# A change to a kernel

A Trainium2 kernel in Tile. Each change is traced through the code before it is run; then its result is given, and at the end why.

## The inputs

From the reference program:

~~~python
D_MODEL = 1024
BATCH = 1
SEQ = 256
DEPTH = 1
GRID_W = 64
CTX_LEN = 256
RET_HEADS = 8
RET_QK_DIM = 64
RET_V_DIM = 128
RET_QK_WIDTH = RET_HEADS * RET_QK_DIM
RET_V_WIDTH = RET_HEADS * RET_V_DIM
CHUNK = 128
ROPE_BASE = 10000.0
FOURIER_GROUPS = 4
FOURIER_GROUP_DIM = 128
FOURIER_WIDTH = FOURIER_GROUPS * FOURIER_GROUP_DIM
Q_OFF = 0
K_OFF = Q_OFF + RET_QK_WIDTH
V_OFF = K_OFF + RET_QK_WIDTH
G_OFF = V_OFF + RET_V_WIDTH
F_OFF = G_OFF + RET_V_WIDTH
IN_COLS = F_OFF + FOURIER_WIDTH
N_BRANCHES = 2
FFN_DIM = 2816
CONV_W = 3
N_MOD = 6
EPS = 1e-6
CHUNK_2 = 64
RMS_EPS = 1e-6
RW_HEADS = 8
RW_HEAD_DIM = 64
RW_WIDTH = RW_HEADS * RW_HEAD_DIM
RW_DECAY_LORA = 64
RW_AAA_LORA = 64
RW_GATE_LORA = 128
RW_GN_EPS = 64e-5
ML_HEADS = 4
ML_HEAD_DIM = 128
ML_WIDTH = ML_HEADS * ML_HEAD_DIM
ML_CONV = 4
ML_NORM_EPS = 1e-5
N_BRANCH = 2
PEER_HEADS = 8
PEER_KEYS = 128
PEER_EXPERTS = PEER_KEYS * PEER_KEYS
PEER_QDIM = 256
PEER_HALF = PEER_QDIM // 2
PEER_TOPK = 16
def setup_inputs(seed=0):
    out = dict(first_inputs(seed))
    for name, value in second_inputs(seed + 1).items():
        if name != "x":
            out[name + "_2"] = value
    return out
def setup_inputs(seed=0):
    import zlib
    import numpy as np
    out = dict(_drawn_inputs(seed))
    spreads = {}
    factors = {'b_mod': 2.731,
     'b_branch_gate': 36.556,
     'conv_b': 6.423,
     'norm1_g_2': 2.767,
     'rw_a0_2': 3.164,
     'rw_k_k_2': 64.0,
     'rw_k_a_2': 4.749,
     'rw_gn_w_2': 41.584,
     'rw_gn_b_2': 41.92,
     'ml_conv_q_b_2': 59.304,
     'ml_conv_k_b_2': 63.312,
     'ml_b_i_2': 64.0,
     'ml_norm_w_2': 39.84,
     'gate_b_2': 7.488,
     'norm2_g_2': 25.536,
     'final_g_2': 7.718}
    for name, (base, spread) in spreads.items():
        noise = np.random.default_rng([zlib.crc32(name.encode()), seed]).standard_normal(out[name].shape)
        drawn = base * np.exp(spread * noise) if base else spread * noise
        out[name] = __import__('jax').numpy.asarray(drawn.astype(out[name].dtype))
    for name, factor in factors.items():
        out[name] = (out[name] * factor).astype(out[name].dtype)
    return out
~~~

## The kernel

This version passes the check below. Parts that the changes do not touch are left out, as marked.

~~~python
import math
from contextlib import ExitStack
import numpy as np
import concourse.bass as bass
import concourse.tile as tile
from concourse import mybir
from concourse._compat import with_exitstack
F32 = mybir.dt.float32
F32R = mybir.dt.float32r
BF16 = mybir.dt.bfloat16
U32 = mybir.dt.uint32
AF = mybir.ActivationFunctionType
ALU = mybir.AluOpType
AX = mybir.AxisListType
PSUM = bass.MemoryType.PSUM
P = 128
T = 256
D = 1024
KT = D // P
NB = T // P
RH = 8
FFN = 2816
NUP = 11
TOPK = 16
PH = 8
# ... lines 26 to 31 left out
def _blob(parts):
# ... lines 33 to 40 left out
    return np.ascontiguousarray(np.concatenate(arrs, axis=1)), cols
def _consts1():
# ... lines 43 to 45 left out
    row = (t // 64).astype(np.float32)
    col = (t % 64).astype(np.float32)
    ang = np.concatenate([row[:, None] * inv, col[:, None] * inv], axis=-1).astype(np.float32)
# ... lines 49 to 57 left out
    dl = np.concatenate([np.cos(al)[:, :129], np.sin(al)[:, 1:128]], axis=1) / 16.0
    ad = 2 * np.pi * np.outer(p, p) / P
    dd = np.concatenate([np.cos(ad), -np.sin(ad), np.sin(ad)], axis=1) / math.sqrt(P)
    global _DFT
    _DFT = np.ascontiguousarray(np.concatenate([dl[:P], dl[P:], dd], axis=1).astype(np.float32))
# ... lines 63 to 68 left out
def _consts2():
    p = np.arange(P)
    t = np.arange(T)
    same = (p[:, None] // 64) == (p[None, :] // 64)
    strict = same & (p[:, None] < p[None, :])
    incl = same & (p[:, None] <= p[None, :])
    lev = []
# ... lines 76 to 81 stand in the diff
    hst = np.zeros((8, 4, P))
    for tl in range(4):
        hst[2 * tl + p // 64, tl, p] = 1
    sel4 = np.zeros((4, 4, P))
    for h in range(4):
        sel4[h, h, :] = 1
    fsel = np.zeros((8, 4))
    for h in range(4):
        fsel[4 + h, h] = 1
# ... lines 91 to 98 stand in the diff
    ]
def _cols(v):
    return np.asarray(v).reshape(-1, P).T
def _vec1(i):
    lk = np.arange(P)[:, None] + P * np.arange(2)[None, :]
    parts = [
        ("bmod", _cols(i["b_mod"][0])), ("n1w", _cols(i["norm1_w"][0])), ("n2w", _cols(i["norm2_w"][0])),
        ("fnw", _cols(i["final_norm_w"])), ("bbg", _cols(i["b_branch_gate"][0])),
        ("cw", np.stack([_cols(i["conv_w"][0, j]) for j in range(3)], axis=1)),
# ... lines 108 to 110 left out
        ("cv", np.stack([_cols(i["c"][0]), _cols(i["c_ctx"])], axis=2)),
        ("wl", np.stack([255 - lk, lk], axis=1)),
    ]
    return parts
def _vec2(i):
    g = lambda n: i[n + "_2"][0]
    parts = [
# ... lines 118 to 120 left out
        ("cqw", np.stack([_cols(g("ml_conv_q_w")[j]) for j in range(4)], axis=1)), ("cqb", _cols(g("ml_conv_q_b"))),
        ("ckw", np.stack([_cols(g("ml_conv_k_w")[j]) for j in range(4)], axis=1)), ("ckb", _cols(g("ml_conv_k_b"))),
# ... lines 123 to 129 left out
def _layout(i):
# ... lines 131 to 134 left out
    io = np.ascontiguousarray(np.stack([np.eye(P), np.ones((P, P)), np.ones((P, P)), np.tile(np.arange(P), (P, 1))], axis=1).astype(np.float32))
    ft = lambda x: np.ascontiguousarray(x.T.reshape(KT, P, T).transpose(1, 0, 2))
    wup = i["w_up"][0]
    wup = np.concatenate([np.concatenate([wup[:, j * 256:(j + 1) * 256], wup[:, FFN + j * 256:FFN + (j + 1) * 256]], axis=1)
                          for j in range(NUP)], axis=1)
    w2 = i["w_in_2"][0]
    a = {
        "xt": ft(i["x"][0]), "ct": ft(i["ctx"][0]),
        "vec1": v1, "con1": k1, "cv2": v2, "io": io, "dft": _DFT,
        "lora": np.ascontiguousarray(np.concatenate(
            [np.concatenate([i["rw_w_up_2"][0], i["rw_a_up_2"][0]], axis=0), i["rw_g_up_2"][0]], axis=1)),
# ... lines 146 to 155 left out
        "uv": np.ascontiguousarray(np.concatenate([i["peer_u_2"][0], i["peer_v_2"][0]], axis=1)),
# ... lines 157 to 160 left out
def pulls(work, n):
    def f():
        for _ in range(n):
            next(work, None)
    return f
class _Slots:
    def __init__(self, classes):
        self.classes = sorted(classes)
        self.pool = {c: pool for c, _, pool in classes}
        self.free_ = {c: [f"s{c}_{i}" for i in range(n)] for c, n, _ in classes}
        self.at = {}
    def __call__(self, shape, name, dt=F32):
        n = int(np.prod(shape[1:])) * 4
        c = next(c for c, *_ in self.classes if c >= n)
        tag = self.free_[c].pop(0)
        t = self.pool[c].tile(shape, dt, tag=tag, name=name)
        self.at[name] = (c, tag)
        return t
    def free(self, *names):
        for n in names:
            c, tag = self.at.pop(n)
            self.free_[c].append(tag)
class _Builder:
# ... lines 184 to 189 left out
        if self.dbg is not None and name in self.dbg:
            self.nc.sync.dma_start(self.dbg[name], ap)
    def ps(self, name, dt=F32):
        return self.pp.tile([P, 512], dt, tag="b", name=name, bufs=4)
    def psd(self, name):
        return self.pp.tile([P, 512], F32, tag="d", name=name, bufs=4)
    def tmp(self, shape, name, dt=F32):
        n = int(np.prod(shape[1:]))
        tag, bufs = next(x[1:] for x in ((64, "t0", 8), (256, "t1", 6), (512, "t2", 4)) if x[0] >= n)
        return self.tp.tile(shape, dt, tag=tag, name=name, bufs=bufs)
    def split(self, src, h, l):
        self.nc.scalar.copy(h, src)
# ... lines 202 to 213 left out
    def mm_b(self, ps, w, xs, k0, kts, c0, start, stop, n=P):
        nc, (xh, xl), (wh, wl) = self.nc, xs, w
        for k in range(kts):
            s, e = start and k == 0, stop and k == kts - 1
            p, q = wh[:, k, c0:c0 + n], wl[:, k, c0:c0 + n]
            nc.tensor.matmul(ps, p, xh[:, k0 + k, :], start=s, stop=False, skip_group_check=True)
            nc.tensor.matmul(ps, p, xl[:, k0 + k, :], start=False, stop=False, skip_group_check=True)
            nc.tensor.matmul(ps, q, xh[:, k0 + k, :], start=False, stop=e, skip_group_check=True)
# ... lines 222 to 229 left out
    def lin(self, src, kts, n, bs=(), as_=(), beside=None):
        for _ in self.lin_units(src, kts, n, bs, as_, beside):
            pass
    def lin_units(self, src, kts, n, bs=(), as_=(), beside=None):
        pb = [[self.psd("psb").rearrange("p (a t) -> p a t", a=2) for _ in range(n // 256)] for _ in bs]
        pa = [[self.psd("psa") for _ in range(NB)] for _ in as_]
        st = min(1024 // n, kts)
        for k0 in range(0, kts, st):
            w = self.ahead.pop(0) if self.ahead or src is None else self.weights(src[:, k0:k0 + st], n, st)
            if beside is not None:
                beside()
            s, e = k0 == 0, k0 + st == kts
            for (x, _), pl in zip(bs, pb):
                for i in range(n // P):
                    self.mm_b(pl[i // 2][:, i % 2], w, x, k0, st, i * P, s and i % 2 == 0, e)
            for (x, _), pl in zip(as_, pa):
                for b in range(NB):
                    self.mm_a(pl[b][:, :n], w, x, k0, st, b, n, s, e)
            yield
        for (_, f), pl in zip(bs, pb):
            for i, ps in enumerate(pl):
                f(ps, 2 * i)
        for (_, f), pl in zip(as_, pa):
            for b, ps in enumerate(pl):
                f(ps[:, :n], b)
    def squares(self, xt, last=0, warm=False):
        nc = self.nc
        self.pss = self.ps("pss") if self.busy else self.psd("pss")
        for k in range(KT):
            sq = self.tmp([P, T], "sq")
# ... lines 260 to 268 left out
    def rstd(self, xt, sums=None):
# ... lines 270 to 272 left out
        for _ in sums:
            pass
        ps = self.pss
        r = self.tmp([P, T], "rstd")
# ... lines 277 to 279 left out
    def rstd2(self, xt, w, r):
        nc = self.nc
        ps = self.psd("pss")
        for k in range(KT):
            sq = self.tmp([P, T], "sq")
# ... lines 285 to 288 left out
        q = self.tmp([P, T], "rstd")
        nc.scalar.activation(q, ps[:, :T], AF.Sqrt, bias=self.eps2, scale=1.0 / D)
        nc.vector.reciprocal(q, q)
        ps = self.psd("psrr").rearrange("p (a t) -> p a t", a=2)
        for i in range(2):
            nc.tensor.matmul(ps[:, i], self.ident[:, 64 * i:64 * i + 1].to_broadcast([P, P]), q, start=True, stop=True)
        nc.scalar.copy(r, ps)
    def norming(self, xt, r, mul, add, h, l):
        nc = self.nc
        for k in range(KT):
            t = self.tmp([P, T], "nt")
# ... lines 300 to 327 left out
    def rope(self, dst, scale):
        nc = self.nc
        def consume(ps, n0):
            s = self.tmp([P, 2, T], "rs")
# ... lines 332 to 335 left out
            u = self.tmp([P, 2, T], "ru")
            nc.vector.tensor_mul(u, pr, self.C1("sin")[:, None, :].to_broadcast([P, 2, T]))
            d = dst[:, n0:n0 + 2]
            nc.vector.tensor_mul(d, s, self.C1("cos")[:, None, :].to_broadcast([P, 2, T]))
            nc.vector.tensor_add(d, d, u)
        return consume
    def block1(self, xt):
        nc, tc, a, S = self.nc, self.tc, self.a, self.S
        V = self.V1
        xct = S([P, KT, T], "xct")
        ident, ones = self.ident, self.ones
# ... lines 347 to 357 left out
        def mod_first(j):
            ps = self.ps("psm")
            for k0 in range(0, KT, 2):
                wh, wl = self.weights(a["wmod"][j][:, k0:k0 + 2])
                for k in range(2):
                    s, e = k0 + k == 0, k0 + k == KT - 1
                    nc.tensor.matmul(ps[:4], cs2[:, k0 + k], wh[:, k], start=s, stop=e, skip_group_check=True)
                    nc.tensor.matmul(ps[:2], cs2[:, k0 + k, :2], wl[:, k], start=False, stop=e, skip_group_check=True)
                if k0 + 2 < KT:
                    yield
            row = self.tmp([4, 512], "mrow")
            nc.scalar.copy(row, ps[:4])
            pt = self.ps("pst").rearrange("p (n c) -> p n c", c=4)
            for n in range(4):
                nc.tensor.transpose(pt[:, n, :], row[:, n * P:(n + 1) * P], ident[:4, :4])
            js = slice(4 * j, 4 * j + 4)
            t = self.tmp([P, 4, 2], "mt")
            nc.vector.tensor_add(t, pt[:, :4, :2], V("bmod")[:, js, None].to_broadcast([P, 4, 2]))
# ... lines 376 to 378 left out
        def mod_rest():
# ... lines 380 to 399 left out
            S.free("macc0", "macc1")
# ... lines 401 to 403 left out
        def scales(j):
            js = slice(4 * j, 4 * j + 4)
            for i, m in enumerate((mod, modc)):
# ... lines 407 to 412 left out
        for i, (p, d) in enumerate((("dfp", "dfr"), ("dbp", "dbr"))):
# ... lines 414 to 427 left out
        nc.sync.dma_start(xt, a["xt"])
        r = self.rstd(xt)
        first = mod_first(2)
        pulls(first, 4)()
        scales(0)
        hc = tuple(S([P, KT, T], "hc" + i, F32R) for i in "hl")
# ... lines 434 to 439 stand in the diff
        gf = self.lin_units(a["win"][6], KT, 512, as_=[(hx, fcopy)])
        second = mod_first(1), mod_first(3)
        work = {"s": soon, "m": second[0], "n": second[1], "q": gq, "f": gf}
        for i in START:
            if i == "x":
                nc.sync.dma_start(xct, a["ct"])
# ... lines 446 to 451 left out
            elif i == "l":
                self.C1 = C = self.blob(a["con1"], self.v1c[1], "con1", "blob", self.wid)
# ... lines 454 to 456 left out
        kt = S([P, 4, T], "kt")
        kw = S([P, 2, 2, 512], "kw")
        def kctx(ps, b):
            ps = ps.rearrange("p (h d) -> p h d", h=8)
            for i in range(2):
                nc.vector.tensor_mul(kw[:, i, b].rearrange("p (h d) -> p h d", h=8), ps,
                                     wctx[:, i, b, :, None].to_broadcast([P, 8, 64]))
# ... lines 464 to 468 left out
        self.lin(a["win"][1], KT, 512, bs=[(hx, self.rope(kt, 1.0))], as_=[(hc, kctx)], beside=pulls(late, 2))
        S.free("xct")
        v = S([P, 2, D], "v")
        vc = S([P, 2, D], "vc")
        for j in range(2):
            def copy_to(dst, j=j):
                def f(ps, b):
                    nc.scalar.copy(dst[:, b, j * 512:(j + 1) * 512], ps)
# ... lines 477 to 490 stand in the diff
        self.dump("kt", kt)
        self.dump("st", st)
# ... lines 493 to 499 stand in the diff
                    nc.scalar.activation(qd[:, i], C(n), AF.Exp, scale=lgp[:, i, h // 2:h // 2 + 1])
                    nc.vector.tensor_mul(qd[:, i], qd[:, i], qt[:, h // 2])
            e = self.tmp([P, 384], "toe")
            nc.vector.tensor_scalar(e, C("toepb"), lgr[:, 1, h:h + 1], None, op0=ALU.mult)
            nc.vector.scalar_tensor_tensor(e, C("toepa"), lgr[:, 0, h:h + 1], e, op0=ALU.mult, op1=ALU.add)
            nc.scalar.activation(e, e, AF.Exp)
            nc.vector.tensor_add(e[:, 128:256], e[:, 128:256], ident)
# ... lines 507 to 513 stand in the diff
                q = po[:, b * P:(b + 1) * P]
# ... lines 515 to 527 stand in the diff
                nc.scalar.activation(gs[:, b, j * 512:(j + 1) * 512], ps, AF.Silu)
            self.lin(a["win"][4 + j], KT, 512, as_=[(hx, silu)], beside=beside)
        gr = S([P, KT, T], "gr")
        gf = S([P, KT, T], "gf")
        for j in range(4):
            def gates(ps, n0, j=j):
                for i in range(2):
                    n = 4 * j + n0 + i
                    nc.scalar.activation((gr if n < 8 else gf)[:, n % 8], ps[:, i], AF.Sigmoid, bias=V("bbg")[:, n:n + 1])
            self.lin(a["wbg"][j], KT, 512, bs=[(hx, gates)], beside=beside)
        foh = S([P, 4, T], "foh", F32R)
        fol = S([P, 4, T], "fol", F32R)
        dl = self.tmp([P, 2, T], "dl")
        nc.gpsimd.dma_start(dl, a["dft"][:, :512].rearrange("p (b t) -> p b t", b=2))
        dd = self.tmp([P, 3, P], "dd")
        nc.gpsimd.dma_start(dd, a["dft"][:, 512:].rearrange("p (a e) -> p a e", a=3))
        for g in range(4):
# ... lines 545 to 547 left out
            s = self.tmp([P, 2, T], "fs")
            nc.scalar.copy(s[:, 0], ps[:, :T])
            nc.vector.tensor_copy(s[:, 1, :127], ps[:, 127:0:-1])
            nc.vector.tensor_copy(s[:, 1, 127:254], ps[:, 255:128:-1])
            pz = self.ps("psz")
            for i, (w, x) in enumerate(((0, s[:, 0, :129]), (0, s[:, 1, :127]), (1, s[:, 0, 129:]), (2, s[:, 1, 127:254]))):
                o0, o1 = ((0, 129), (129, 256), (1, 128), (129, 256))[i]
# ... lines 555 to 561 stand in the diff
        for b in range(2):
            for h in range(RH):
                hs = slice(h * P, (h + 1) * P)
                nc.vector.tensor_scalar(o[:, b, hs], o[:, b, hs], stat[:, b, h, 0:1], rs[:, b, h:h + 1],
                                        op0=ALU.subtract, op1=ALU.mult)
            nc.vector.tensor_mul(o[:, b], o[:, b], gs[:, b])
        roh, rol = (self.hp.tile([P, KT, T], F32R, tag=i, name="ro" + i) for i in "hl")
        for b in range(2):
            for q in range(2):
                pt = self.ps("pstr").rearrange("p (a t) -> p a t", a=4)
                for i in range(4):
                    nc.tensor.transpose(pt[:, i], o[:, b, (4 * q + i) * P:(4 * q + i + 1) * P], ident)
                self.split(pt, roh[:, 4 * q:4 * q + 4, b * P:(b + 1) * P], rol[:, 4 * q:4 * q + 4, b * P:(b + 1) * P])
        S.free("gs", "o")
        mh, ml = self.merge(beside, gr, gf, (a["wro"], KT, (roh, rol)), (a["wfo"], 4, (foh, fol)))
        S.free("foh", "fol", "gr", "gf")
        sums = self.squares(xt, last=3, warm=True)
        def half():
            yield beside()
            yield beside()
            for _ in range(2):
                for _ in range(2):
                    next(sums)
                yield beside()
        half = pulls(half(), 1)
        for j in range(2):
# ... lines 588 to 591 left out
            self.lin(a["wo"][j], KT, 512, bs=[((mh, ml), yout)], beside=half if j else beside)
        S.free("mh", "ml")
        self.dump("x1", xt)
        for _ in rest:
# ... lines 596 to 601 left out
        acc = [self.ps("acc").rearrange("p (a t) -> p a t", a=2) for _ in range(4)]
        def down(j, fh, fl):
# ... lines 604 to 608 left out
            S.free("fh%d" % j, "fl%d" % j)
# ... lines 610 to 612 left out
        nc.vector.tensor_copy(sc[:, :, 1], f2[:, :, None].to_broadcast([P, KT, 64]))
        late = []
        for j in range(NUP):
            act = {}
            def conv(ps, n0, j=j):
                cv = self.tmp([P, 2, T], "cv")
# ... lines 619 to 624 left out
            self.lin(a["wup"][j], KT, 512, bs=[(h2, conv)], beside=None if j else pulls(soon, 2))
# ... lines 626 to 639 left out
    def merge(self, beside, gr, gf, one, two):
        nc, S = self.nc, self.S
        for j in range(2):
# ... lines 643 to 645 left out
            self.lin(two[0][j], two[1], 512, bs=[(two[2], first)], beside=beside)
# ... lines 647 to 649 left out
        for j in range(2):
# ... lines 651 to 655 left out
            self.lin(one[0][j], one[1], 512, bs=[(x, second)], beside=beside)
        return mh, ml
    def block2(self, xt, C, V):
        nc, tc, a, S = self.nc, self.tc, self.a, self.S
# ... lines 660 to 664 left out
        r = self.tmp([P, 2, T], "rstd2")
# ... lines 666 to 673 left out
        chain = self.chain(hx, soon, xt, r, C, V)
# ... lines 675 to 678 left out
        def vcopy(ps, b):
            nc.scalar.copy(va[:, b, :, :P], ps.rearrange("p (h d) -> p h d", h=4))
# ... lines 681 to 696 left out
        for n, m in BESIDE:
            w, bs, as_ = lins[n]
            self.lin(w, KT, 512, bs=bs, as_=as_, beside=pulls(chain, m))
        while self.yr is None:
            next(chain)
        def last():
            for _ in chain:
# ... lines 704 to 706 left out
        S.free("yrh", "yrl", "ymh", "yml", "gr", "gf")
# ... lines 708 to 716 left out
        for j in range(2):
# ... lines 718 to 720 left out
            self.lin(a["wo2"][j], KT, 512, bs=[((mh, ml), yout)], beside=pulls(work, 1) if j else None)
        for i in range(4):
            self.ahead.append(self.weights(a["wqa"][i // 2][:, 4 * (i % 2):4 * (i % 2) + 4], 256, 4))
        for _ in work:
            pass
        S.free("mh", "ml")
        self.dump("x4", xt)
    def chain(self, hx, soon, xt, r, C, V):
        heads = self.mlstm(C, V)
        for i, _ in enumerate(self.rwkv(hx, soon, xt, r, C, V)):
            yield
            if i == GATES:
                self.ml_gates(hx, C, V)
# ... lines 734 to 737 left out
    def rwkv(self, hx, soon, xt, r, C, V):
        nc, tc, a, S = self.nc, self.tc, self.a, self.S
        ident, rp = self.ident, self.cp
        omu = rp.tile([P, 14], F32, name="omu")
        nc.vector.tensor_scalar(omu, V("mu"), -1.0, 1.0, op0=ALU.mult, op1=ALU.add)
        def shift(dst, m0, by=None):
            def consume(ps, n0):
                if by is not None:
                    u = self.tmp([P, 2, T], "zu")
                    nc.vector.tensor_mul(u, ps, by[:, None, :].to_broadcast([P, 2, T]))
# ... lines 748 to 753 left out
        zl = self.tmp([P, 2, T], "zl")
        raw, work = self.raw
        both = r[:, 1]
        def ahead():
            pulls(work, 4)()
            yield
            for _ in work:
                pass
            self.rstd2(xt, self.sc, r)
            S.free("sc")
            yield
            for _ in range(3):
                pulls(soon, 2)()
                yield
            for _ in soon:
# ... lines 769 to 771 left out
        self.lin(a["wlo"][0], KT, 256, bs=[(raw, shift(zl, 12, both))], beside=beside)
        self.early()
        zk = S([P, 4, T], "zk")
        self.lin(a["wrw"][1], KT, 512, bs=[(raw, shift(zk, 4, both))], beside=beside)
        S.free("rawh", "rawl")
# ... lines 777 to 782 left out
        first = self.rwkv_first(zl, zk, z, C, V)
        self.lin(a["wrw"][0], KT, 512, bs=[(hx, shift(zr, 0))], beside=pulls(first, 1))
        self.lin(a["wrw"][2], KT, 512, bs=[(hx, shift(zv, 8))], beside=pulls(first, 1))
        for _ in first:
            pass
        lw, at, gt, kk, nr = (z[n] for n in ("lw", "at", "gt", "kk", "nr"))
        yield
        kr = S([P, 4, 2, 2, P], "kr")
        bz = [S([P, 4, 4, 64], "bz%d" % b) for b in range(2)]
        bon, vs = at, lw
# ... lines 793 to 796 left out
        half = lambda x: x.rearrange("p (c t) -> p c t", c=2)
        for n in range(4):
            c = math.exp(-0.5)
            cl = self.tmp([P, T], "cl")
            nc.vector.tensor_tensor_scan(cl, C("reset"), lw[:, n], 0.0, op0=ALU.mult, op1=ALU.add)
            pm = self.tmp([P, T], "pm")
            nc.vector.tensor_sub(pm, cl, lw[:, n])
            nc.scalar.activation(pm, pm, AF.Exp, scale=-c)
            pd = self.tmp([P, T], "pd")
            nc.scalar.activation(pd, cl, AF.Exp, scale=-c)
            nc.scalar.activation(cl, cl, AF.Exp, scale=c)
            nc.scalar.copy(pend[:, n], pd.rearrange("p (c t) -> p c t", c=4)[:, :, 63])
            ps = self.ps("psn")
            nc.tensor.matmul(ps[:, :T], C("hst")[:, n], nr, start=True, stop=True)
            nc.vector.tensor_mul(kk[:, n], kk[:, n], ps[:, :T])
            nc.vector.tensor_mul(kr[:, n, :, 0], sp(kk[:, n]), sp(pm))
            nc.vector.tensor_mul(kr[:, n, :, 1], sp(zr[:, n]), sp(pd))
            bt = self.tmp([P, T], "bt")
            nc.vector.tensor_mul(bt, kk[:, n], at[:, n])
            for b in range(2):
                bs = slice(b * P, (b + 1) * P)
                nc.vector.tensor_mul(bz[b][:, n, ::3], half(bt[:, bs]), half(cl[:, bs]))
            nc.scalar.activation(at[:, n], at[:, n], AF.Identity, bias=oka[:, n:n + 1], scale=V("ka")[:, n:n + 1])
            nc.vector.tensor_mul(zk[:, n], zk[:, n], at[:, n])
            sq = self.tmp([P, T], "sqb")
            nc.vector.scalar_tensor_tensor(sq, zr[:, n], V("rk")[:, n:n + 1], zk[:, n], op0=ALU.mult, op1=ALU.mult)
            ps = self.ps("psbo")
            nc.tensor.matmul(ps[:, :T], C("bones"), sq, start=True, stop=True)
            nc.vector.tensor_mul(bon[:, n], ps[:, :T], zv[:, n])
            for b in range(2):
                bs = slice(b * P, (b + 1) * P)
                nc.vector.tensor_mul(bz[b][:, n, 1:3], half(zk[:, n, bs]), half(cl[:, bs]))
                for c in range(2):
                    nc.scalar.copy(vs[:, n, b * P + c * 64:b * P + c * 64 + 64], zv[:, n, b * P + 64 - c * 64:b * P + P - c * 64])
            yield
        S.free("kkn", "zr", "zk", "zv")
        zs = [self.cp.tile([P, 4, 64], F32, name="zs%d" % i) for i in range(4)]
        nc.vector.memset(zs[0], 0.0)
        yt = S([P, 4, T], "yt")
        mts = [S([P, 4, 4, P], "mt%d" % i) for i in range(2)]
# ... lines 837 to 842 stand in the diff
            for name in (("z0", "z1", "v", "q"), ("z0", "v", "q"))[b]:
                d = S([P, 4, P], "tm" + name)
                ps = self.ps("pstm").rearrange("p (a t) -> p a t", a=4)
                for n in range(4):
                    src = {"z0": bz[b][:, n, :2].rearrange("p a t -> p (a t)"), "z1": bz[b][:, n, 2:].rearrange("p a t -> p (a t)"),
                           "v": vs[:, n, bs], "q": kr[:, n, b, 0]}[name]
                    nc.tensor.transpose(ps[:, n], src, ident)
# ... lines 850 to 857 stand in the diff
                    ps = self.ps("psmt").rearrange("p (h c a t) -> p h c a t", h=2, c=2, a=2)
                    for x in range(2):
                        n = 2 * g + x
                        for c in range(2):
                            nc.tensor.matmul(ps[:, x, c], bz[b][rows, n, 2 * c:2 * c + 2].rearrange("p a t -> p (a t)"),
                                             kr[rows, n, b, :, c * 64:c * 64 + 64], start=True, stop=True)
                    for c in range(2):
                        for k in range(2):
                            r0 = 64 * (c ^ k)
                            src = slice(r0, r0 + 64)
                            nc.vector.tensor_mul(mts[g][src, i::2, 2 * k:2 * k + 2, c * 64:c * 64 + 64], ps[src, :, c],
                                                 C("rwmask")[src, None, :, r0:r0 + 64].to_broadcast([64, 2, 2, 64]))
# ... lines 870 to 898 stand in the diff
            ktt = S([P, 4, P], "ktt")
            u = S([P, 512], "u")
            uv = S([P, 512], "uv")
            ps = self.ps("psk").rearrange("p (n t) -> p n t", n=4)
# ... lines 903 to 916 stand in the diff
                ch = 2 * b + half
                tr = slice(64 * half, 64 * half + 64)
                if ch == 0:
                    nc.vector.tensor_copy(u[tr], uv[tr])
                else:
                    split2 = lambda x: x.rearrange("p (n a d) -> p a n d", n=4, a=2)
                    for i in range(2):
                        ps = self.ps("psu").rearrange("p (n d) -> p n d", n=8)
                        rows = slice(64 * i, 64 * i + 64)
                        for n in range(4):
                            nc.tensor.matmul(ps[tr, n], ktt[rows, n, tr], zs[ch][rows, n], start=True, stop=True)
                        nc.vector.tensor_sub(split2(u)[tr, i], split2(uv)[tr, i], ps[tr, :4])
                if ch < 3:
                    z = zs[ch + 1]
                    for i, (y, tx) in enumerate(((tm["v"], slice(64 - 64 * half, P - 64 * half)), (u, tr))):
                        ps = self.ps("psz2").rearrange("p (n d) -> p n d", n=8)
                        for h in range(RH):
                            rows = slice(64 * (h % 2), 64 * (h % 2) + 64)
                            hs = slice(h * 64, (h + 1) * 64)
                            nc.tensor.matmul(ps[rows, h // 2], tm["z%d" % half][tx, hs], y[tx, hs], start=True, stop=True)
# ... lines 937 to 955 stand in the diff
        for n in range(4):
            y = yt[:, n]
            ps = self.ps("psgn")
            nc.tensor.matmul(ps[:, :T], C("bones"), y, start=True, stop=True)
            nc.vector.scalar_tensor_tensor(y, ps[:, :T], -1.0 / 64, y, op0=ALU.mult, op1=ALU.add)
            sq = self.tmp([P, T], "sqg")
            nc.scalar.activation(sq, y, AF.Square)
            nc.tensor.matmul(pv[:8, :T], C("hs")[:, n], sq, start=n == 0, stop=n == 3)
            if n % 2:
                yield
        rs = self.tmp([8, T], "rsg")
        nc.scalar.activation(rs, pv[:8, :T], AF.Sqrt, bias=self.eps_gn[:8], scale=1.0 / 64)
        nc.vector.reciprocal(rs, rs)
        for n in range(4):
            y = yt[:, n]
            ps = self.ps("psgn")
            nc.tensor.matmul(ps[:, :T], C("hst")[:, n], rs, start=True, stop=True)
# ... lines 973 to 978 left out
        self.dump("yrw", yt)
        S.free("yt", "at", "grw")
        self.yr = yrh, yrl
    def rwkv_first(self, zl, zk, z, C, V):
        nc, a, S = self.nc, self.a, self.S
# ... lines 984 to 987 left out
        lw = S([P, 4, T], "lw")
        at = S([P, 4, T], "at")
        gt = S([P, 4, T], "grw")
        for n in range(4):
            cs = slice(n * P, (n + 1) * P)
            ps = self.ps("psl")
            nc.tensor.matmul(ps[:, :T], lora[:64, cs], zl[:64, 0], start=True, stop=True)
            nc.scalar.activation(lw[:, n], ps[:, :T], AF.Sigmoid, bias=V("w0")[:, n:n + 1])
# ... lines 996 to 1000 left out
            nc.scalar.copy(gt[:, n], ps[:, :T])
# ... lines 1002 to 1005 left out
        for n in range(4):
            nc.vector.tensor_scalar(kk[:, n], zk[:, n], V("kk")[:, n:n + 1], None, op0=ALU.mult)
            sq = self.tmp([P, T], "sqk")
            nc.scalar.activation(sq, kk[:, n], AF.Square)
            nc.tensor.matmul(pn[:8, :T], C("hs")[:, n], sq, start=n == 0, stop=n == 3)
# ... lines 1011 to 1015 left out
        z.update(lw=lw, at=at, gt=gt, kk=kk, nr=nr)
        yield
    def ml_gates(self, hx, C, V):
        nc, a = self.nc, self.a
        ident, mp = self.ident, self.cp
        ps = self.ps("psi")
        self.mm_b(ps[:8, :T], self.weights(a["wif"][0], 8, KT), hx, 0, KT, 0, True, True, 8)
        zi = self.tmp([8, T], "zi")
        nc.scalar.copy(zi, ps[:8, :T])
        pf = self.ps("psfg")
        nc.tensor.matmul(pf[:4, :T], C("fsel"), zi, start=True, stop=True)
        fg = self.tmp([4, T], "fgate")
        nc.vector.tensor_scalar(fg, pf[:4, :T], V("bf"), None, op0=ALU.add)
        ea = self.tmp([4, T], "ea")
# ... lines 1030 to 1033 left out
        bc = self.tmp([4, T], "bc")
        nc.vector.tensor_tensor_scan(bc, self.onesrow[:4], fg, 0.0, op0=ALU.mult, op1=ALU.add)
        gr = self.tmp([4, T], "grr")
# ... lines 1037 to 1039 left out
        mm = self.tmp([4, T], "mm")
        nc.vector.tensor_add(mm, bc, rho)
        gc = mp.tile([P, 2, 2, 4], F32, name="gc")
        ps = self.ps("psgc").rearrange("p (a c) -> p a c", c=4)
        for i, s in enumerate((gr, mm)):
            for b in range(2):
                nc.tensor.transpose(ps[:, 2 * i + b, :], s[:, b * P:(b + 1) * P], ident[:4, :4])
# ... lines 1047 to 1064 left out
    def mlstm(self, C, V):
        nc, tc, a, S = self.nc, self.tc, self.a, self.S
        ident, mp = self.ident, self.cp
        qt, kt, og, va, rho, gc = self.pre["mq"], self.pre["mk"], self.pre["og"], self.va, self.rho, self.gc
# ... lines 1069 to 1071 left out
        for h in range(4):
            pr = self.ps("psrho")
            nc.tensor.matmul(pr[:, :T], C("sel4")[:, h], rho, start=True, stop=True)
            pts = []
            for s in range(2):
                t0 = s * P
                n = T - t0
                e = self.tmp([P, T], "me")
                nc.vector.tensor_scalar(e[:, :n], pr[:, t0:T], gc[:, 0, s, h:h + 1], 0.0, op0=ALU.subtract, op1=ALU.max)
                nc.scalar.activation(e[:, :n], e[:, :n], AF.Exp, scale=-1.0)
                nc.vector.tensor_mul(e[:, :P], e[:, :P], C("causal"))
                ps = self.ps("psms")
                nc.tensor.matmul(ps[:, :n], kt[:, h, t0:t0 + P], qt[:, h, t0:], start=True, stop=True)
                pt = self.tmp([P, T], "mpt")
                nc.vector.tensor_mul(pt[:, :n], ps[:, :n], e[:, :n])
                pts.append(pt)
            for b in range(2):
# ... lines 1089 to 1092 left out
                bs = self.tmp([P, 6], "mbs")
                nc.vector.bn_stats(bs, po[:, :P])
                nc.vector.bn_aggr(stat[:, b, h], bs)
                nc.scalar.copy(num[:, b, h], po[:, :P])
            yield
        S.free("mq", "mk")
    def mlstm_end(self, V):
        nc, S, ident, mp = self.nc, self.S, self.ident, self.cp
# ... lines 1101 to 1104 left out
        for h in (1, 3):
            hs = slice(h - 1, h + 1)
            d, r = den[:, :, hs], vr[:, :, hs]
            nc.vector.tensor_max(d, d, gc[:, 1, :, hs])
            nc.vector.reciprocal(d, d)
            nc.vector.tensor_mul(r, stat[:, :, hs, 1], d)
# ... lines 1111 to 1114 left out
            for g in (h - 1, h):
# ... lines 1116 to 1118 left out
                for b in range(2):
                    nc.tensor.transpose(ps[:, b * P:(b + 1) * P], num[:, b, g], ident)
# ... lines 1121 to 1123 left out
        S.free("num")
        self.dump("yml", og)
        S.free("og")
        self.ym = ymh, yml
    def first_queries(self, xt):
        nc = self.nc
        self.acc = [[self.ps("acc") for _ in range(2)] for _ in range(NB)]
# ... lines 1131 to 1133 left out
        for h in range(2):
            q = qs[:, 4 * h:4 * h + 4].rearrange("p (i b) t -> p i (b t)", i=2)
            def cq(ps, n0):
                nc.scalar.copy(q, ps)
            self.lin(self.a["wqa"][h], KT, 256, bs=[(self.scaled, cq)])
            for b in range(NB):
# ... lines 1140 to 1143 left out
                nc.scalar.copy(s, ps[:, :2])
# ... lines 1145 to 1147 left out
            for b in range(NB):
                for k in range(KT):
                    nc.tensor.matmul(self.acc[b][k // 4][:, k % 4 * P:(k % 4 + 1) * P], xt[:, k, b * P:(b + 1) * P], self.ident,
                                     start=k % 4 == 0, stop=False, skip_group_check=True)
# ... lines 1152 to 1155 left out
    def topk(self, s, b, h0, nh):
# ... lines 1157 to 1170 left out
        nc.scalar.copy(sf, si)
# ... lines 1172 to 1174 left out
        for h in range(nh):
            nc.vector.tensor_add(cd[:, h], sv[:, 2 * h, :, None].to_broadcast([P, TOPK, TOPK]),
                                 sv[:, 2 * h + 1, None, :].to_broadcast([P, TOPK, TOPK]))
# ... lines 1178 to 1185 left out
        for w in range(2):
            oh = self.k2([P, nh, TOPK, TOPK], "oh", BF16)
            for h in range(nh):
                nc.vector.tensor_tensor(oh[:, h], pf[:, w, h, :, None].to_broadcast([P, TOPK, TOPK]),
                                        self.iota[:, None, :TOPK].to_broadcast([P, TOPK, TOPK]), op=ALU.is_equal)
                nc.vector.tensor_mul(oh[:, h], oh[:, h], sf[:, 2 * h + w, None, :].to_broadcast([P, TOPK, TOPK]))
            nc.vector.tensor_reduce(key[:, w], oh, axis=AX.X, op=ALU.add)
            if w == 0:
                yield
        hs = slice(h0, h0 + nh)
        ins = nc.vector.scalar_tensor_tensor(self.rows[b][:, hs], key[:, 0], float(P), key[:, 1], op0=ALU.mult, op1=ALU.add)
# ... lines 1197 to 1209 left out
    def experts(self):
        nc, a, kp, bp = self.nc, self.a, self.kp, self.bp
        ident, acc = self.ident, self.acc
        self.rows = [bp.tile([P, PH, TOPK], U32, name="rows%d" % b) for b in range(NB)]
# ... lines 1214 to 1216 left out
        n2 = bp.tile([P, 2 * D], F32, tag="uv", name="n2", bufs=RING)[:, :D]
# ... lines 1218 to 1273 left out
        tiles = {}
# ... lines 1275 to 1282 left out
            tiles[w] = t = bp.tile([P, 2 * D], F32, tag="uv", name="uv", bufs=RING)
# ... lines 1284 to 1302 left out
        def advance(j, i=None):
            st = streams[j]
# ... lines 1305 to 1354 left out
def tile_blocks(ctx, tc, a, v1c, v2c, out, dbg=None):
# ... lines 1356 to 1368 left out
    k.ident, k.ones, k.onesrow = io[:, 0], io[:, 1], io[:, 1:3].rearrange("p a t -> p (a t)")
# ... lines 1370 to 1372 left out
    with ExitStack() as c0:
        k.cp = c0.enter_context(tc.tile_pool(name="cb", bufs=1))
        pools = [c0.enter_context(tc.tile_pool(name=n, bufs=1)) for n in ("sb", "sa")]
        k.S = _Slots([(2048, 7, pools[1]), (4096, 12, held), (8192, 6, pools[0])])
# ... lines 1377 to 1382 left out
        C = V = k.blob(a["cv2"], v2c, "cv2", "blob", wid, nc.gpsimd)
        k.block2(xt, C, V)
        k.first_queries(xt)
    with ExitStack() as c1:
        k.bp = c1.enter_context(tc.tile_pool(name="w", bufs=1, reuse_waits="tile"))
# ... lines 1388 to 1401 left out
~~~

## The check

Each version is built for the chip and then run in the instruction-level simulator with its race detector on. The run must end, and the outputs must be finite and agree with the reference within bounds. A version can fail by a data race, a semaphore race, a deadlock, NaN or inf, wrong values, a read of memory that it has not written, or a refusal by the build. The simulator fills memory that was never written with NaN and refuses most reads of bytes that still belong to an earlier tile. Tile gives a tile its slot at its first write; tiles of one tag take their slots in the order in which the code first writes them, while other ready work may be reordered; a deadlock over slots is found when the kernel is built. The race detector takes semaphore waits and drains, with what follows from them, as order. Queue order serves between TensorE's matmuls and transposes, except in the row-tile case below; on another engine it does not order a compute instruction's write after an earlier compute instruction's read, whatever the distance. It also counts as data races, when nothing orders them, two engines on one PSUM bank and 32-partition quadrant, reads included; two matmuls from different row tiles of one tiling mode into one bank and quadrant; and two Pool instructions in which different Q7 cores both read or both write the same 16 partitions, the cores being counted from each operand's start partition. A wait on an engine's compute instruction covers its earlier compute instructions. Most reads of SBUF or PSUM bytes last written under another tensor's name are refused, padding included.

## Change 1, to the kernel above

~~~diff
--- before.py
+++ after.py
@@ -76,6 +76,7 @@
     for s in (1, 2, 4, 8, 16, 32):
         i, j = p[:, None], p[None, :]
         lev.append((i // (2 * s) == j // (2 * s)) & (i % (2 * s) >= s) & (j % (2 * s) < s))
+    half = lambda x: np.concatenate([x[:64, :64], x[64:, 64:]], axis=0)
     hs = np.zeros((P, 4, 8))
     for tl in range(4):
         hs[p, tl, 2 * tl + p // 64] = 1
@@ -91,8 +92,8 @@
     return [
         ("bones", same),
         ("rwmask", np.stack([strict, incl], axis=1)),
-        ("lev", np.stack(lev[1:], axis=1)),
-        ("lev1t", lev[0].T),
+        ("lev", np.stack([half(x) for x in lev[1:]], axis=1)),
+        ("lev1t", half(lev[0].T)), ("id64", half(np.eye(P))),
         ("hs", hs), ("hst", hst), ("sel4", sel4), ("fsel", fsel),
         ("reset", np.tile((t % 64 != 0), (P, 1))),
         ("causal", p[:, None] <= p[None, :]),
@@ -434,6 +435,9 @@
         hx, soon = self.normed(xt, r, m1[:, 0], mod[:, 0:8])
         qt = S([P, 4, T], "qt")
         f = S([P, 2, 512], "f")
+        qz = [S([P, 4, T], "qz%d" % i) for i in range(2)]
+        nc.gpsimd.memset(qz[0][64:], 0.0)
+        nc.gpsimd.memset(qz[1][:64], 0.0)
         def fcopy(ps, b):
             nc.scalar.copy(f[:, b], ps)
         gq = self.lin_units(a["win"][0], KT, 512, bs=[(hx, self.rope(qt, 0.125))])
@@ -477,14 +481,21 @@
                 return f
             self.lin(a["win"][2 + j], KT, 512, as_=[(hc, copy_to(vc)), (hx, copy_to(v))], beside=beside)
         S.free("hch", "hcl")
-        st = S([P, 2, 4, P], "st")
+        st = S([P, 2, RH, P], "st")
+        nc.gpsimd.memset(st[64:, :, ::2], 0.0)
+        nc.gpsimd.memset(st[:64, :, 1::2], 0.0)
+        for i in range(2):
+            r = slice(64 * i, 64 * i + 64)
+            nc.gpsimd.tensor_copy(qz[i][r], qt[r])
         for i in range(2):
             ps = self.ps("psst").rearrange("p (a e) -> p a e", a=4)
             for h in range(RH):
                 for b in range(2):
                     nc.tensor.matmul(ps[64 * (h % 2):64 * (h % 2) + 64, h // 2, :], kw[:, i, b, h * 64:(h + 1) * 64],
                                      vc[:, b, h * P:(h + 1) * P], start=b == 0, stop=b == 1)
-            nc.scalar.copy(st[:, i], ps)
+            for b in range(2):
+                r = slice(64 * b, 64 * b + 64)
+                nc.scalar.copy(st[r, i, b::2], ps[r])
         next(rest)
         S.free("kw", "vc")
         self.dump("qt", qt)
@@ -493,7 +504,6 @@
         stat = cp.tile([P, 2, RH, 2], F32, name="stat")
         o = S([P, 2, D], "o")
         for h in range(RH):
-            rows = slice(64 * (h % 2), 64 * (h % 2) + 64)
             if h % 2 == 0:
                 qd = self.tmp([P, 2, T], "qd")
                 for i, n in enumerate(("ip1", "rev")):
@@ -507,7 +517,7 @@
             ps = self.ps("pssc").rearrange("p (a t) -> p a t", a=2)
             pt = self.tmp([P, 2, T], "pt")
             for j in range(2):
-                nc.tensor.matmul(ps[:, j], kt[rows, h // 2, j * P:(j + 1) * P], qt[rows, h // 2, :], start=True, stop=True)
+                nc.tensor.matmul(ps[:, j], kt[:, h // 2, j * P:(j + 1) * P], qz[h % 2][:, h // 2, :], start=True, stop=True)
                 nc.vector.tensor_mul(pt[:, j], ps[:, j], e[:, 128:384] if j == 0 else e[:, 0:256])
             po = self.ps("pso")
             for b in range(2):
@@ -515,13 +525,14 @@
                 for j in range(2):
                     nc.tensor.matmul(q, pt[:, j, b * P:(b + 1) * P], v[:, j, h * P:(h + 1) * P], start=j == 0, stop=False)
                 for i in range(2):
-                    nc.tensor.matmul(q, qd[rows, i, b * P:(b + 1) * P], st[rows, i, h // 2, :], start=False, stop=i == 1)
+                    nc.tensor.matmul(q, qd[:, i, b * P:(b + 1) * P], st[:, i, h], start=False, stop=i == 1)
             for b in range(2):
                 bs = self.tmp([P, 6], "bs")
                 nc.vector.bn_stats(bs, po[:, b * P:(b + 1) * P])
                 nc.vector.bn_aggr(stat[:, b, h], bs)
             nc.scalar.copy(o[:, :, h * P:(h + 1) * P], po[:, :256].rearrange("p (b e) -> p b e", b=2))
         self.dump("o", o)
+        S.free("v", "kt", "qt", "st", "qz0", "qz1")
         gs = S([P, 2, D], "gs")
         for j in range(2):
             def silu(ps, b, j=j):
@@ -555,7 +566,6 @@
                 nc.tensor.matmul(pz[:, o0:o1], dd[:, w], x, start=i == 0, stop=i > 1, skip_group_check=True)
             self.split(pz[:, :T], foh[:, g], fol[:, g])
         S.free("f")
-        S.free("v", "kt", "qt", "st")
         rs = cp.tile([P, 2, RH], F32, name="rs8")
         nc.scalar.activation(rs, stat[:, :, :, 1], AF.Sqrt, bias=self.eps)
         nc.vector.reciprocal(rs, rs)
@@ -837,6 +847,9 @@
         mt = lambda h, i: mts[h // 4][:, h % 4, i]
         for x in mts:
             nc.gpsimd.memset(x, 0.0)
+        qz = S([P, 2, 4, P], "qz")
+        nc.gpsimd.memset(qz, 0.0)
+        chunks = [slice(64 * c, 64 * c + 64) for c in range(2)]
         for b in range(2):
             bs = slice(b * P, (b + 1) * P)
             tm = {}
@@ -850,8 +863,8 @@
                 nc.scalar.copy(d, ps)
                 tm[name] = d.rearrange("p n d -> p (n d)")
             yield
-            rt = S([P, RH, P], "rt")
-            tt = S([P, RH, P], "tt")
+            rtt = S([P, 2, RH, 64], "rtt")
+            rt, tt = rtt[:, 0], rtt[:, 1]
             for g in range(2):
                 for i in range(2):
                     rows = slice(64 * i, 64 * i + 64)
@@ -870,29 +883,32 @@
                 yield
             def turn():
                 for g in range(2):
-                    ps = self.ps("pstt").rearrange("p (a t) -> p a t", a=4)
-                    for y in range(4):
-                        nc.tensor.transpose(ps[:, y], rt[:, 4 * g + y], ident)
-                    nc.scalar.copy(tt[:, 4 * g:4 * g + 4], ps)
-            idb = ident[:, None, :].to_broadcast([P, 4, P])
+                    ps = self.ps("pstt").rearrange("p (c a t) -> p c a t", c=2, a=4)
+                    for c, r in enumerate(chunks):
+                        for y in range(4):
+                            nc.tensor.transpose(ps[:64, c, y], rt[r, 4 * g + y], ident[r, r])
+                        nc.scalar.copy(tt[r, 4 * g:4 * g + 4], ps[:64, c])
+            idb = C("id64")[:, None, :].to_broadcast([P, 4, 64])
             for g in range(2):
                 ys = slice(4 * g, 4 * g + 4)
-                nc.vector.tensor_mul(rt[:, ys], mts[g][:, :, 0], C("lev1t")[:, None, :].to_broadcast([P, 4, P]))
+                for r in chunks:
+                    nc.vector.tensor_mul(rt[r, ys], mts[g][r, :, 0, r], C("lev1t")[r, None, :].to_broadcast([64, 4, 64]))
                 nc.vector.tensor_sub(rt[:, ys], idb, rt[:, ys])
             turn()
             yield
             for lv in range(1, 6):
                 for g in range(2):
                     ys = slice(4 * g, 4 * g + 4)
-                    ps = self.ps("psq").rearrange("p (a t) -> p a t", a=4)
+                    ps = self.ps("psq").rearrange("p (a t) -> p a t", t=64)
                     for y in range(4):
                         nc.tensor.matmul(ps[:, y], mt(4 * g + y, 0), tt[:, 4 * g + y], start=True, stop=True)
-                    q = self.tmp([P, 4, P], "q")
-                    nc.vector.tensor_mul(q, ps, C("lev")[:, lv - 1, None, :].to_broadcast([P, 4, P]))
-                    p2 = self.ps("psr2").rearrange("p (a t) -> p a t", a=4)
+                    q = qz[:, g]
+                    for r in chunks:
+                        nc.vector.tensor_mul(q[r, :, r], ps[r, :4], C("lev")[r, lv - 1, None, :].to_broadcast([64, 4, 64]))
+                    p2 = self.ps("psr2").rearrange("p (a t) -> p a t", t=64)
                     for y in range(4):
                         nc.tensor.matmul(p2[:, y], q[:, y], rt[:, 4 * g + y], start=True, stop=True)
-                    nc.vector.tensor_sub(rt[:, ys], rt[:, ys], p2)
+                    nc.vector.tensor_sub(rt[:, ys], rt[:, ys], p2[:, :4])
                 if lv < 5:
                     turn()
                 yield
@@ -903,14 +919,17 @@
             pm = self.ps("psm2")
             for h in range(RH):
                 hs = slice(h * 64, (h + 1) * 64)
-                nc.tensor.matmul(ps[64 * (h % 2):64 * (h % 2) + 64, h // 2], tm["q"][:, hs], rt[:, h], start=True, stop=True)
                 nc.tensor.matmul(pm[:, hs], mt(h, 2), tm["v"][:, hs], start=True, stop=True)
+            nc.scalar.copy(u, pm)
+            for r in chunks:
+                for h in range(RH):
+                    nc.tensor.matmul(ps[64 * (h % 2):64 * (h % 2) + 64, h // 2, r], tm["q"][r, h * 64:(h + 1) * 64], rt[r, h], start=True, stop=True)
             nc.scalar.copy(ktt, ps)
-            nc.scalar.copy(u, pm)
             pu = self.ps("psu")
-            for h in range(RH):
-                hs = slice(h * 64, (h + 1) * 64)
-                nc.tensor.matmul(pu[:, hs], rt[:, h], u[:, hs], start=True, stop=True)
+            for r in chunks:
+                for h in range(RH):
+                    hs = slice(h * 64, (h + 1) * 64)
+                    nc.tensor.matmul(pu[r, hs], rt[r, h], u[r, hs], start=True, stop=True)
             nc.scalar.activation(uv, pu, AF.Copy, scale=-1.0)
             yield
             for half in range(2):
@@ -937,19 +956,23 @@
                         nc.vector.tensor_add(z, ps[:, :4], z if i else zs[ch])
                     nc.vector.tensor_mul(z, z, pend[:, :, ch:ch + 1].to_broadcast([P, 4, 64]))
                 yield
-            ps = self.ps("psy").rearrange("p (n t) -> p n t", n=4)
+            py = [self.ps("psy").rearrange("p (n t) -> p n t", n=4) for _ in range(2)]
+            at2 = lambda h: (slice(64 * (h % 2), 64 * (h % 2) + 64), h // 2, slice(h * 64, (h + 1) * 64))
             for h in range(RH):
-                rows = slice(64 * (h % 2), 64 * (h % 2) + 64)
-                hs = slice(h * 64, (h + 1) * 64)
-                n = h // 2
-                nc.tensor.matmul(ps[rows, n], tm["v"][:, hs], mt(h, 3), start=True, stop=False)
-                nc.tensor.matmul(ps[rows, n], u[:, hs], mt(h, 1), start=False, stop=False)
+                rows, n, hs = at2(h)
+                nc.tensor.matmul(py[h % 2][rows, n], tm["v"][:, hs], mt(h, 3), start=n == 0, stop=False, skip_group_check=True)
+                nc.tensor.matmul(py[h % 2][rows, n], u[:, hs], mt(h, 1), start=False, stop=False, skip_group_check=True)
+            for h in range(RH):
+                rows, n, hs = at2(h)
                 for half in range(2):
                     tr = slice(64 * half, 64 * half + 64)
-                    nc.tensor.matmul(ps[rows, n, tr], zs[2 * b + half][rows, n], kr[rows, n, b, 1, tr], start=False, stop=half == 1)
-            nc.scalar.copy(yt[:, :, bs], ps)
-            S.free("tmz0", *(("tmz1",) if b == 0 else ()), "tmv", "tmq", "rt", "tt", "ktt", "u", "uv")
-        S.free("kr", "bz0", "bz1", "lw", "mt0", "mt1")
+                    nc.tensor.matmul(py[h % 2][rows, n, tr], zs[2 * b + half][rows, n], kr[rows, n, b, 1, tr], start=False,
+                                     stop=n == 3 and half == 1, skip_group_check=True)
+            for i in range(2):
+                rows = at2(i)[0]
+                nc.scalar.copy(yt[rows, :, bs], py[i][rows])
+            S.free("tmz0", *(("tmz1",) if b == 0 else ()), "tmv", "tmq", "rtt", "ktt", "u", "uv")
+        S.free("kr", "bz0", "bz1", "lw", "mt0", "mt1", "qz")
         yrh = S([P, 4, T], "yrh", F32R)
         yrl = S([P, 4, T], "yrl", F32R)
         pv = self.ps("psgv")
~~~

### Trace

1. The hunks, in order.
- Constants: `lev` and `lev1t` shrink to 64 columns through `half`; `id64` is new.
- block1: tiles `qz0`, `qz1` [P,4,T], half zeroed on Pool. `st` grows to [P,2,8,P] with Pool memsets; Pool copies `qt` into `qz`; the score and state matmuls use all 128 rows; the `S.free` moves earlier.
- rwkv: tile `qz` [P,2,4,P] zeroed; `rt`, `tt` become views of `rtt` [P,2,8,64].
- `turn()`: 64×64 transposes into `ps[:64, c, y]`, tag "b".
- The level loop writes `q` into `qz`.
- `psk` and `psu` matmuls split by `chunks`.
- `psy` becomes two PSUM tiles.

2. Constants. `half` stacks the two diagonal 64×64 blocks into [128,64]. With s ≤ 32 every `lev` entry lies inside a diagonal block, so no entry is lost. `id64[p, j]` is 1 at j = p mod 64.

3. Slots. `qz0`, `qz1` take 4·256·4 = 4096 bytes each, class 4096 with 12 tags. `st` is 2·8·128·4 = 8192 bytes, class 8192 with 6 tags. At its allocation `xct`, `hch`, `hcl` are freed; `v`, `vc` are live. `kw` is live too; other live names sit in left-out lines, so the count cannot be formed. In rwkv, `rt` and `tt` (two 4096 tags) become `rtt` (one), and `qz` takes the one released: the peak inside the loop is unchanged.

4. block1 values. `qz[0]` holds `qt` on rows 0–63 and zero on 64–127; `qz[1]` the reverse. For h=0, `kt[:, 0, ...]` against `qz[0][:, 0]` sums rows 0–63 only; h=7 uses `qz[1][:, 3]`, rows 64–127. Both equal the old slices. For `st`: `ps[r]` with b=0 holds heads 0,2,4,6 and goes to `st[0:64, i, 0::2]`; b=1 holds 1,3,5,7 and goes to `st[64:, i, 1::2]`. The memsets cover `st[64:, :, ::2]` and `st[:64, :, 1::2]`, the complement. `qd` is written on all partitions, so the product is finite. The printed reads of `v`, `kt`, `qt`, `st` end in the head loop, before the moved free.

5. Pool neighbours in block1. Do different cores meet on the same 16 partitions? Counted from each operand's start, `memset(qz[0][64:])` puts cores 0–3 on partitions 64–127 and `memset(qz[1][:64])` puts cores 0–3 on 0–63: disjoint partitions. `st[64:]` and the copy `qz[1][64:] <- qt[64:]` both map cores 0–3 to 64–127. In rwkv, `memset(x, 0.0)` on `mts` and `memset(qz, 0.0)` both start at partition 0, same mapping. A full-width Pool instruction beside a 64-start one would conflict if both read or both write and nothing orders them, and any such neighbour in block1 lies in left-out lines.

6. `turn()`, by hand. `ps` is one [P,512] tile of tag "b", one 2 KiB bank, viewed as c=2, a=4, t=64. For g=0:
- c=0, r=0:64: four transposes read `rt[0:64, y]` and `ident[0:64, 0:64]`, write `ps[:64, 0, y]`, columns 0–255. Then `nc.scalar.copy(tt[0:64, 0:4], ps[:64, 0])`.
- c=1, r=64:128: four transposes read `rt[64:128, y]` and `ident[64:128, 64:128]`, write `ps[:64, 1, y]`, columns 256–511.
The Trainium skill, TensorE page, states that the row tile follows the operands' start partition and the column tile the output's. So c=0 is tile (0,0), c=1 is tile (64,0), both 64×64, both into partitions 0–63 of one bank. Are they ordered? The ScalarE copy stands between them in program order. It reads the bank and waits on the fourth c=0 transpose. Tile serializes a same-bank pair of two engines within a tensor, so the first c=1 transpose waits on that copy. The chain transposes c=0 → copy → transposes c=1 consists of semaphore waits, which closes the suspicion.

7. Level loop. `mt(h,0)` is [128,128], zero off the diagonal blocks through the `mts` memset. Against `tt[:, h]` [128,64] it gives, on rows of chunk c, that chunk's 64×64 product. `q[r, :, r]` fills only the diagonal blocks of `qz[:, g]`; the rest stays zero from the memset. All these matmuls have K=128 and start at partition 0, one row tile. The SBUF inputs `mts[g][r, :, 0, r]` and `C("lev1t")[r]` start on the same partition. `p2[:, :4]` is exactly the written 256 columns.

8. `psk`. `ps` is one bank, view n=4, t=128. The loop is `for r in chunks: for h in range(RH)`.
- r=0:64, h=0: operands `tm["q"][0:64, 0:64]`, `rt[0:64, 0]`; output `ps[0:64, 0, 0:64]`; tile (0,0).
- r=0:64, h=7: output `ps[64:128, 3, 0:64]`; tile (0,64).
- r=64:128, h=0: operands start at partition 64; output `ps[0:64, 0, 64:128]`; tile (64,0).
- r=64:128, h=1: output `ps[64:128, 0, 64:128]`; tile (64,64), issued two places after the r=0:64, h=7 matmul.
So quadrants 0–1 receive row tiles 0 and 64 from even heads, quadrants 2–3 receive both from odd heads, all in 64×64 mode and in one bank. What stands between the two passes? `nc.scalar.copy(u, pm)` comes before both and reads another tile. `nc.scalar.copy(ktt, ps)` comes after both. The operands `tm["q"]` and `rt` are both complete in program order before the loop; the last `tensor_sub(rt[:, ys], ...)` writes all 128 partitions at once, so the second pass needs no wait that the first has not already met, and none of its producers follows a first-pass matmul. Between these two passes Tile gives the TensorE instructions queue order only, which does not serve across row tiles of one tiling mode in one bank and quadrant. The Trainium skill, PSUM page, states that different row tiles cannot use one bank together, that software must synchronise them, and that such writes raise the collision error. Disjoint columns do not help. The old form used K=128 operands, a single row tile. This is an unordered pair in one bank and quadrant, met at b=0.

9. `psu`. r=0:64 writes `pu[0:64, hs]`, tile (0,0); r=64:128 writes `pu[64:128, hs]`, tile (64,64). Different row tiles, but quadrants 0–1 against 2–3, so no shared quadrant. `u` is written by `nc.scalar.copy(u, pm)` beforehand.

10. `py`. `py[0]` takes even heads on rows 0–63, `py[1]` odd heads on 64–127, separate banks. The K=64 matmuls into `py[0]` all start at partition 0, those into `py[1]` at 64. `start=n == 0` clears the bits once per bank; n=1..3 overwrite fresh columns, and the later matmuls add. Two live tiles fit in `bufs=4`.

11. Weighing. No printed line forces a build refusal; the slot counts of step 3 remain open. The transposes of step 6 are closed by the intervening copy. The `psk` loop of step 8 puts row tiles 0 and 64 into one bank and quadrant with only queue order between them, which the check counts as a data race on every schedule. The forecast is a failure by data race there, at b=0 in rwkv.

Verdict before the run: it fails with a data race (chance of passing: 10 in 100).

### Result

The version failed with a data race.

~~~text
PsumBankConflict: PSUM bank conflict (core 0): PE WRITE(psk_6844) and the earlier PE WRITE(psk_6844) both use PSUM bank 1, partitions 0-31, and nothing orders them: the earlier instruction is PE instruction #4316 and engine PE is only synchronized with PE instructions through #4301. PSUM collision: two Tensor Engine matmuls from different row tiles (stationary operands at SBUF partitions 0 and 64, tiling mode 64x64) write the same PSUM bank quadrant (partitions 0-63 and 0-63) without ordering. The PE array runs different row tiles of one tiling mode concurrently; on trn2 this is NRT error 1004 (PSUM_COLLISION) at 4 or more fp32 columns per matmul and silently wrong sums at 1-2 columns.
Prior Instruction I-6861 :  PE Matmult out=[dt.float32@psk_6844_set+384:[[512, 64], [1, 64]]] in=[dt.float32@rtt_6236_set+384:[[1024, 64], [1, 64]], dt.float32@tmq_6199_set+384:[[512, 64], [1, 64]]] start_tensor_calc=True stop_tensor_calc=True tile_size=(64, 64) tile_position=(0, 0) 
Current Instruction I-6863 :  PE Matmult out=[dt.float32@psk_6844_set+64:[[512, 64], [1, 64]]] in=[dt.float32@rtt_6236_set+65536:[[1024, 64], [1, 64]], dt.float32@tmq_6199_set+32768:[[512, 64], [1, 64]]] start_tensor_calc=True stop_tensor_calc=True tile_size=(64, 64) tile_position=(64, 0) 
~~~

## Trying a fix

Step 8 found it: I-6861 is h=7 of the first pass, row tile 0 (`psk` +384), and I-6863 is h=1 of the second, row tile 64 (+64). Here each row tile of `psk` gets its own bank, as the 64-row matmuls of `psy` have. The other printed 64-row matmuls keep row tiles apart by tile, quadrant or copy.

~~~diff
--- before.py
+++ after.py
@@ -916,5 +916,4 @@
             u = S([P, 512], "u")
             uv = S([P, 512], "uv")
-            ps = self.ps("psk").rearrange("p (n t) -> p n t", n=4)
             pm = self.ps("psm2")
             for h in range(RH):
@@ -923,7 +922,8 @@
             nc.scalar.copy(u, pm)
             for r in chunks:
+                ps = self.ps("psk").rearrange("p (n t) -> p n t", n=4)
                 for h in range(RH):
                     nc.tensor.matmul(ps[64 * (h % 2):64 * (h % 2) + 64, h // 2, r], tm["q"][r, h * 64:(h + 1) * 64], rt[r, h], start=True, stop=True)
-            nc.scalar.copy(ktt, ps)
+                nc.scalar.copy(ktt[:, :, r], ps[:, :, r])
             pu = self.ps("psu")
             for r in chunks:
~~~

Each `psk` tile now receives one row tile, and its copy reads only the columns written, so the two copies fill `ktt` without touching unwritten PSUM. `psm2` and two `psk` tiles fit the four slots of tag `b`, and each is released by a ScalarE copy. The remaining risk is a fault behind this one, in `psu`, the split `psy` or the values; their quadrants, banks and accumulation flags come out right by hand, so a pass is likely. Chance of passing: 86 in 100.

The patched version passed the check.

The pass confirms that one `psk` tile per row tile cures the fault; the patched version was not run on a chip. It adds no wait between the two passes and keeps the change whole, at the price of one more tile of tag `b` and a second copy into `ktt`. The try's cause misnames both heads: "I-6861 is h=7" should be h=6, and "I-6863 is h=1" should be h=0. Both write partitions 0–63. No other printed place needs mending.

## Why change 1 failed

The rule comes from the Trainium skill, "PSUM — Partial Sum Buffer": different row tiles must not use one bank at once, and software has to synchronise them. The single `self.ps("psk")` tile was safe before the change, because `tm["q"][:, hs]` and `rt[:, h]` spanned 128 partitions, one row tile.

A chip would be harmed too: at 64 fp32 columns per matmul the same page gives error 1004 (not run on a chip).

The trace in hindsight. Step 8 decided it and holds. It listed the later instruction of the reported pair (r=64:128, h=0); the earlier one, h=6, was not among its listed trips.

Steps 3 and 5 rested on left-out lines. The build succeeded, which settles the slot counts of step 3, and the patched version passes with the Pool lines of step 5 unchanged. It also keeps `turn()` with one tile and the copy between its two row tiles, which bears out step 6, and one `psu` tile for both chunks, which bears out step 9. The trace named no second fault, and none showed.

To carry over. When a change splits the contraction rows of a matmul into slices, as 128 rows into 64 here, list for each matmul its operand start partition, tiling mode, output bank and output quadrants. Two row tiles of one tiling mode that share a bank and quadrant need separate PSUM tiles, or a semaphore-backed dependency or an explicit drain between them, even with disjoint columns.
